# A change to a kernel

A Trainium2 kernel in Tile. Each change is traced through the code before it is run; then its result is given, and at the end why.

## The inputs

From the reference program:

~~~python
D_MODEL = 1024
BATCH = 1
SEQ = 512
DEPTH = 2
DEC_BATCH = 8
DEC_SEQ = 16
PAST_LEN = 128
CHUNK = 64
N_MIXERS = 2
N_RET_LAYERS = (DEPTH + 1) // 2
N_SGU_LAYERS = DEPTH // 2
RET_HEADS = 4
RET_DK = D_MODEL // RET_HEADS
RET_DV = 2 * RET_DK
RET_QK = RET_HEADS * RET_DK
RET_V = RET_HEADS * RET_DV
ROPE_BASE = 10000.0
SGU_CHUNK = 128
SGU_GROUPS = 4
SGU_D = 3 * D_MODEL
SGU_DG = SGU_D // SGU_GROUPS
FFN_D = 2816
CONV_W = 3
EPS = 1e-6
kernel_name = "hybrid_retention_sgu_convffn_stream_step"
_first_inputs = setup_inputs
_narrow_inputs = setup_inputs
~~~

The reference program's inputs, by name, type and shape:

~~~text
x_prompt: float32 [1, 512, 1024]
x_sample: float32 [8, 16, 1024]
state_ret: float32 [1, 8, 4, 256, 512]
state_ffn_conv: float32 [2, 8, 2, 5632]
c_prompt: float32 [1, 1024]
c_sample: float32 [8, 1024]
w_ada: float32 [2, 1024, 6144]
b_ada: float32 [2, 6144]
norm_mix_g: float32 [2, 1024]
norm_ffn_g: float32 [2, 1024]
ret_w_in: float32 [1, 1024, 6144]
ret_gn_g: float32 [1, 2048]
ret_w_out: float32 [1, 2048, 1024]
sgu_w_in: float32 [1, 1024, 6144]
sgu_ln_g: float32 [1, 3072]
sgu_ln_b: float32 [1, 3072]
sgu_w_s: float32 [1, 4, 128, 128]
sgu_b_s: float32 [1, 4, 128]
sgu_w_out: float32 [1, 3072, 1024]
ffn_w_up: float32 [2, 1024, 5632]
ffn_conv_w: float32 [2, 3, 5632]
ffn_conv_b: float32 [2, 5632]
ffn_w_down: float32 [2, 2816, 1024]
final_g: float32 [1024]
~~~

## The kernel

This version passes the check below. Parts that the changes do not touch are left out, as marked.

~~~python
from contextlib import ExitStack
import numpy as np
import concourse.bacc as bacc
import concourse.bass as bass
import concourse.tile as tile
from concourse import mybir
from concourse.bass_utils import run_bass_kernel_spmd
from concourse.masks import make_identity
F32 = mybir.dt.float32
F32R = mybir.dt.float32r
I32 = mybir.dt.int32
ACT = mybir.ActivationFunctionType
ALU = mybir.AluOpType
PSUM = bass.MemoryType.PSUM
DRAM = bass.MemoryType.DRAM
D = 1024
KD = 8
SEQ = 512
NB = 8
T = 16
NA, NBH = 384, 256
R = 640
NSEQ = 9
HEADS = 4
DK, DV = 256, 512
SGU = 3072
FFN = 2816
NF = 22
EPS = 1e-6
CH = 64
class Trunk:
    def __init__(self, ctx, tc, io):
        self.tc, self.nc, self.io, self.ctx = tc, tc.nc, io, ctx
        self.const = ctx.enter_context(tc.tile_pool(name="const", bufs=1))
        self.xp = ctx.enter_context(tc.tile_pool(name="xp", bufs=1))
        self.wp = ctx.enter_context(tc.tile_pool(name="wp", bufs=4))
        self.hp = ctx.enter_context(tc.tile_pool(name="hp", bufs=16))
        self.tp = ctx.enter_context(tc.tile_pool(name="tp", bufs=2))
        self.ps = ctx.enter_context(tc.tile_pool(name="ps", bufs=6, space=PSUM))
        self.todo = []
        self.ahead = []
        self.acc = [None, None]
        self.rate = 1
        self.rates = []
        self.dr = ctx.enter_context(tc.tile_pool(name="dr", bufs=2, space=DRAM))
    def bank(self, name="pb"):
        return self.ps.tile([128, 512], F32, tag="b", name=name, bufs=6)
    def sbank(self, name="sb"):
        return self.ps.tile([128, 512], F32, tag="s", name=name, bufs=2)
    def mm(self, out, l, r, start, stop):
        self.last_mm = self.nc.tensor.matmul(out, l, r, start=start, stop=stop).ins
    def split_w(self, src, kt, cols, eng=None):
        n = kt * cols
        self.trickle(self.rates.pop(0) if self.rates else self.rate)
        raw = self.ahead.pop(0) if self.ahead else self.load_w(src, kt, cols)
        hi = self.wp.tile([128, 1024], F32R, tag="wh", name="wh")
        lo = self.wp.tile([128, 1024], F32R, tag="wl", name="wl")
        self.nc.scalar.copy(hi[:, :n], raw[:, :n])
        (eng or self.nc.vector).tensor_tensor(lo[:, :n], raw[:, :n], hi[:, :n].bitcast(F32), op=ALU.subtract)
        v = lambda t: t[:, :n].rearrange("p (k c) -> p k c", k=kt)
        return v(hi), v(lo)
    def load_w(self, src, kt, cols):
        n = kt * cols
        raw = self.wp.tile([128, 1024], F32, tag="wr", name="wr", bufs=3)
        self.nc.sync.dma_start(
            raw[:, :n].rearrange("p (k c) -> p k c", k=kt), src.rearrange("(k p) c -> p k c", p=128)
        )
        return raw
    def preload(self, src, kt, cols):
        self.ahead.append(self.load_w(src, kt, cols))
    def w8(self, w, c0, cols=256):
        out = []
        for kh in range(2):
            hi, lo = self.split_w(w[kh * 512:(kh + 1) * 512, c0:c0 + cols], 4, cols)
            out += [(hi[:, k], lo[:, k]) for k in range(4)]
        return out
    def rstd(self, out, v, n):
        nc, p = self.nc, self.tp
        sh = p.tile([128, n], I32, tag="rs0", name="rs0")
        nc.vector.tensor_scalar(sh, v.bitcast(I32), 1, None, op0=ALU.logical_shift_right)
        sd = p.tile([128, n], I32, tag="rs1", name="rs1")
        nc.vector.tensor_scalar(sd, sh, -1, 0x5F3759DF, op0=ALU.mult, op1=ALU.add)
        c = sd.bitcast(F32)
        for i in range(3):
            a = p.tile([128, n], F32, tag="rsa", name="rsa")
            nc.vector.tensor_tensor(a, c, c, op=ALU.mult)
            b = p.tile([128, n], F32, tag="rsb", name="rsb")
            nc.vector.scalar_tensor_tensor(b, a, -0.5, v, op0=ALU.mult, op1=ALU.mult)
            o = out if i == 2 else p.tile([128, n], F32, tag=f"rsc{i}", name="rsc")
            nc.vector.scalar_tensor_tensor(o, b, 1.5, c, op0=ALU.add, op1=ALU.mult)
            c = o
    def mm3(self, out, w, h, start, stop):
        self.mm(out, w[0], h[0], start, False)
        self.mm(out, w[0], h[1], False, False)
        self.mm(out, w[1], h[0], False, stop)
    def mm3_ws(self, pA, pB, w, h, start, stop):
        whi, wlo = w
        hAh, hAl, hBh, hBl = h
        self.mm(pA, whi, hAh, start, False)
        self.mm(pB, whi, hBh, start, False)
        self.mm(pA, whi, hAl, False, False)
        self.mm(pB, whi, hBl, False, False)
        self.mm(pA, wlo, hAh, False, stop)
        self.mm(pB, wlo, hBh, False, stop)
    def setup(self):
        nc, io, const = self.nc, self.io, self.const
        self.ident = const.tile([128, 128], F32, name="ident")
        make_identity(nc, self.ident)
        self.ones = const.tile([128, 128], F32, name="ones")
        nc.vector.memset(self.ones, 1.0)
        self.xA = [self.xp.tile([128, NA], F32, name=f"xA{d}") for d in range(KD)]
        self.xB = [self.xp.tile([128, NBH], F32, name=f"xB{d}") for d in range(KD)]
        self.mod = [const.tile([128, 48, NSEQ], F32, name=f"mod{l}") for l in range(2)]
        self.sT = const.tile([128, KD, 32], F32, name="sT")
        flat = lambda a: a.rearrange("l c -> (l c)")
        rows = [
            (["ba0", "ba1"], flat(io["b_ada"]), 48),
# ... lines 118 to 126 left out
        self.vec = const.tile([128, nt * 128], F32, name="vec")
        self.vcol = {}
        with self.tc.tile_pool(name="setup", bufs=1, reuse_waits="tile") as sp:
            crow = sp.tile([32, D], F32, name="crow")
            nc.vector.memset(crow, 0.0)
            nc.sync.dma_start(crow[0:1, :], io["c_prompt"])
            nc.sync.dma_start(crow[1:9, :], io["c_sample"])
            vr = [sp.tile([128, 128], F32, name=f"vr{i}") for i in range(nt)]
            if total % 128:
                nc.gpsimd.memset(vr[-1], 0.0)
            r0 = 0
            for names, src, each in rows:
# ... lines 139 to 142 left out
                while done < n:
                    t, p0 = divmod(r0 + done, 128)
                    m = min(n - done, 128 - p0)
                    nc.gpsimd.dma_start(
                        vr[t][p0:p0 + m, :],
                        src[done * 128:(done + m) * 128].rearrange("(r c) -> r c", c=128),
# ... lines 149 to 151 left out
            xr = [sp.tile([128, D], F32, name=f"xr{b}") for b in range(5)]
            def load_x(b):
                src = io["x_prompt"][0, b * 128:(b + 1) * 128, :] if b < 4 else io["x_sample"].rearrange("b t d -> (b t) d")
                nc.sync.dma_start(xr[b], src)
            def turn_x(half):
                for d in range(KD):
                    pb = self.bank()
                    b0, nb = ((0, 3), (3, 2))[half]
                    for b in range(nb):
                        nc.tensor.transpose(pb[:, b * 128:(b + 1) * 128], xr[b0 + b][:, d * 128:(d + 1) * 128], self.ident)
                    if half == 0:
                        nc.vector.tensor_copy(self.xA[d], pb[:, :NA])
                    else:
                        nc.scalar.copy(self.xB[d], pb[:, :NBH])
                    self.square(half, d, half == 0)
# ... lines 167 to 170 left out
            for k in range(KD):
                nc.tensor.transpose(pb[:, k * 32:(k + 1) * 32], crow[:, k * 128:(k + 1) * 128], self.ident[:32, :32])
            nc.vector.tensor_copy(self.sT.rearrange("p k s -> p (k s)"), pb[:, :256])
            def turn_vec(i):
                pb = self.sbank()
                nc.tensor.transpose(pb[:, :128], vr[i], self.ident)
                nc.vector.tensor_copy(self.vec[:, i * 128:(i + 1) * 128], pb[:, :128])
            turn_x(0)
# ... lines 179 to 181 left out
            def lazy(dp):
                if dp == 1:
                    for i in range(2):
                        self.preload(w[0:512, i * D:i * D + 256], 4, 256)
                    load_x(3)
                    load_x(4)
                if dp == 2:
                    turn_x(1)
                    self.preload(w[512:1024, 0:256], 4, 256)
                if dp == 0:
                    turn_vec(0)
                self.ada_pair(dp, sp)
            def after(h, d0):
                if d0 % 4 == 0:
                    for i in range(2):
                        hi, lo = self.split_w(w[d0 * 128:(d0 + 4) * 128, i * D:i * D + 256], 4, 256, nc.gpsimd if d0 == 0 else None)
                        ws[i] += [(hi[:, k], lo[:, k]) for k in range(4)]
                if not first:
                    first.extend(self.bank("pA") for _ in range(4))
# ... lines 201 to 205 left out
                if d0 == 4:
                    with self.tc.issue_after(self.last_mm):
                        for i in range(1, nt):
                            turn_vec(i)
# ... lines 210 to 214 left out
    def ada_pair(self, dp, pool):
        nc, io = self.nc, self.io
        pb = self.bank("pada")
        for part, j0 in enumerate((8 + 2 * dp, 2 * dp)):
            raw = pool.tile([128, KD, 256], F32, tag="wide", name="wide", bufs=4)
            nc.sync.dma_start(raw, io["w_ada"][0, :, j0 * 128:(j0 + 2) * 128].rearrange("(k p) c -> p k c", p=128))
            for k in range(KD):
                v = raw[:, k].rearrange("p (j c q) -> p j c q", c=4, q=32)
                for c in range(4):
                    nc.tensor.matmul(
                        pb[32 * c:32 * c + 32, part * 64:(part + 1) * 64], self.sT[:, k, :], v[:, :, c, :],
                        start=(k == 0 and part == 0), stop=(k == KD - 1 and part == 1), skip_group_check=True,
                    )
        sb = self.tp.tile([128, 128], F32, tag="t2", name="adas", bufs=3)
        nc.scalar.copy(sb, pb[:, :128])
        tr = self.tp.tile([128, 4, 32], F32, tag="t2", name="adat", bufs=3)
        nc.vector.transpose(tr.rearrange("p j s -> p (j s)"), sb)
        for part, j0 in enumerate((8 + 2 * dp, 2 * dp)):
            nc.vector.tensor_tensor(
                self.mod[0][:, j0:j0 + 2, :], tr[:, 2 * part:2 * part + 2, 0:NSEQ],
                self.col("ba0", j0, 2).unsqueeze(2).to_broadcast([128, 2, NSEQ]), op=ALU.add,
            )
    def col(self, name, i, n=1):
        c = self.vcol[name] + i
        return self.vec[:, c:c + n]
    def ada(self, l, m):
        nc, io = self.nc, self.io
        box = []
        def step(k, hf):
            if not box:
                box.append(self.bank("pada"))
            mult(box[0], load(k, hf), k, hf)
        def load(k, hf):
            raw = self.wp.tile([128, 1024], F32, tag="wr", name="wa", bufs=3)
            c0 = m * 2048 + hf * 1024
            nc.sync.dma_start(raw, io["w_ada"][l, k * 128:(k + 1) * 128, c0:c0 + 1024])
            return raw
        def mult(pb, raw, k, hf):
            v = raw.rearrange("p (j c q) -> p j c q", c=4, q=32)
            for c in range(4):
                nc.tensor.matmul(
                    pb[32 * c:32 * c + 32, hf * 256:(hf + 1) * 256], self.sT[:, k, :], v[:, :, c, :],
                    start=(k == 0 and hf == 0), stop=(k == KD - 1 and hf == 1), skip_group_check=True,
                )
            if k == KD - 1 and hf == 1:
                sb = self.tp.tile([128, 512], F32, tag="t2", name="adas", bufs=3)
                nc.scalar.copy(sb, pb)
                tr = self.tp.tile([128, 16, 32], F32, tag="t2", name="adat", bufs=3)
# ... lines 263 to 268 left out
                )
        return [lambda k=k, hf=hf: step(k, hf) for k in range(KD) for hf in range(2)]
    def trickle(self, n):
        for _ in range(min(n, len(self.todo))):
            self.todo.pop(0)()
    def square(self, half, d, quick=False):
        nc = self.nc
        x = (self.xA, self.xB)[half][d]
        n = (NA, NBH)[half]
        if d == 0:
            self.acc[half] = self.tp.tile([128, n], F32, tag=f"acc{half}", name="acc", bufs=1)
            nc.scalar.activation(self.acc[half], x, ACT.Square)
            return
        sq = self.hp.tile([128, n], F32, tag="h1", name="sq") if half else self.tp.tile([128, n], F32, tag="n", name="sq", bufs=4)
        nc.scalar.activation(sq[:, :n], x, ACT.Square)
        eng = nc.vector if d == KD - 1 or quick else nc.gpsimd
        eng.tensor_tensor(self.acc[half], self.acc[half], sq[:, :n], op=ALU.add)
    def norm_rstd(self, half):
# ... lines 287 to 290 left out
        for b in range(nb):
            self.mm(pb[:, 2 * b:2 * b + 2], acc[:, b * 128:(b + 1) * 128], self.ones[:, 0:2], True, True)
        v = self.tp.tile([128, nb], F32, tag="nv", name="nv")
        nc.vector.tensor_scalar(
            v, pb[:, 0:2 * nb].rearrange("p (b two) -> p b two", two=2)[:, :, 0], 1.0 / D, EPS, op0=ALU.mult, op1=ALU.add
        )
        rs = self.tp.tile([128, nb], F32, tag="nrs", name="nrs")
        self.rstd(rs, v, nb)
        return rs, nb
    def norm(self, l, which, lazy=None, after=None):
# ... lines 301 to 305 left out
        Am = self.tp.tile([128, KD, NSEQ], F32, tag="Am", name="Am")
        def scale(d0, n):
            nc.vector.scalar_tensor_tensor(
                Am[:, d0:d0 + n], mod[:, base + 8 + d0:base + 8 + d0 + n, :], 1.0,
                g[:, d0:d0 + n].unsqueeze(2).to_broadcast([128, n, NSEQ]), op0=ALU.add, op1=ALU.mult,
            )
        if lazy is None:
            scale(0, KD)
        sh = lambda d: mod[:, base + d, :]
        early = {}
        def ready(half):
            rs, nb = self.norm_rstd(half)
            dg = self.tp.tile([128, 3, 128], F32, tag="t2", name="dg", bufs=3)
            nc.vector.tensor_tensor(
                dg[:, :nb, :],
                self.ident.unsqueeze(1).to_broadcast([128, nb, 128]),
                rs.unsqueeze(2).to_broadcast([128, nb, 128]),
                op=ALU.mult,
            )
            early[half] = dg, nb
        def spread(half):
            dg, nb = early[half]
            n = nb * 128
            pr = self.sbank("pR")
            self.mm(pr[:, :n], self.ones, dg[:, :nb, :].rearrange("p b c -> p (b c)"), True, True)
            early[half] = nb, n, pr
        def emit(half):
# ... lines 333 to 337 left out
            for d in range(KD):
# ... lines 339 to 346 left out
                u = self.tp.tile([128, NA], F32, tag="n", name="nu", bufs=4)
                nc.vector.tensor_tensor(u[:, :n], pr[:, :n], x, op=ALU.mult)
                f = self.tp.tile([128, NA], F32, tag="n", name="nf", bufs=4)
# ... lines 350 to 356 left out
                if half == 1:
                    us = u[:, 128:256].rearrange("p (b t) -> p b t", t=T)
                    fs = f[:, 128:256].rearrange("p (b t) -> p b t", t=T)
                    bc = lambda a: a[:, 1:NSEQ].unsqueeze(2).to_broadcast([128, NB, T])
                    eng = nc.vector if d in (0, 4) else nc.gpsimd
                    eng.tensor_tensor(us, us, bc(Am[:, d]), op=ALU.mult)
                    eng.tensor_tensor(fs, us, bc(sh(d)), op=ALU.add)
                hi = self.hp.tile([128, n], F32R, tag=f"h{half}", name="hi")
                lo = self.hp.tile([128, n], F32R, tag=f"h{half}", name="lo")
                nc.scalar.copy(hi, f[:, :n])
                eng = nc.vector if half == 1 or d in (0, 5) else nc.gpsimd
                eng.tensor_tensor(lo, f[:, :n], hi.bitcast(F32), op=ALU.subtract)
                res[d][2 * half] = hi
                res[d][2 * half + 1] = lo
                if after is not None and half == 0 and d == 7:
                    spread(1)
                    after(res, 6)
        return res, emit
    def residual(self, l, gbase, d, pA, pB, final):
        self.residual_a(l, gbase, d, pA, final)
        self.residual_b(l, gbase, d, pB, final)
    def residual_a(self, l, gbase, d, pA, final=True):
        g = self.mod[l][:, gbase + d, :]
        self.nc.vector.scalar_tensor_tensor(self.xA[d], pA[:, :NA], g[:, 0:1], self.xA[d], op0=ALU.mult, op1=ALU.add)
        if final:
            self.square(0, d)
    def residual_b(self, l, gbase, d, pB, final=True):
        nc = self.nc
        g = self.mod[l][:, gbase + d, :]
        nc.vector.scalar_tensor_tensor(
            self.xB[d][:, :128], pB[:, :128], g[:, 0:1], self.xB[d][:, :128], op0=ALU.mult, op1=ALU.add
        )
        t = self.tp.tile([128, 128], F32, tag="rest", name="rest")
        nc.vector.tensor_tensor(
            t.rearrange("p (b t) -> p b t", t=T),
            pB[:, 128:256].rearrange("p (b t) -> p b t", t=T),
            g[:, 1:NSEQ].unsqueeze(2).to_broadcast([128, NB, T]),
            op=ALU.mult,
        )
        nc.vector.tensor_tensor(self.xB[d][:, 128:], self.xB[d][:, 128:], t, op=ALU.add)
        if final:
            self.square(1, d)
    def hrow(self, h, k, rb):
        if rb < 3:
            return h[k][0][:, rb * 128:(rb + 1) * 128], h[k][1][:, rb * 128:(rb + 1) * 128]
        return h[k][2][:, (rb - 3) * 128:(rb - 2) * 128], h[k][3][:, (rb - 3) * 128:(rb - 2) * 128]
    def proj_rows(self, h, w, rb):
        pb = self.bank("prow")
        for k in range(KD):
            hh, hl = self.hrow(h, k, rb)
            whi, wlo = w[k]
            self.mm(pb[:, :256], hh, whi, k == 0, False)
            self.mm(pb[:, :256], hh, wlo, False, False)
            self.mm(pb[:, :256], hl, whi, False, k == KD - 1)
        return pb
    def proj_cols(self, h, w, i):
        pA, pB = self.bank("pA"), self.bank("pB")
        for k in range(KD):
            whi, wlo = w[k]
            s = slice(i * 128, (i + 1) * 128)
            self.mm3_ws(pA[:, :NA], pB[:, :NBH], (whi[:, s], wlo[:, s]), h[k], k == 0, k == KD - 1)
        return pA, pB
    def proj_half(self, h, w, i, half):
        n = (NA, NBH)[half]
        pb = self.bank(("pA", "pB")[half])
        s = slice(i * 128, (i + 1) * 128)
        for k in range(KD):
            whi, wlo = w[k]
            self.mm3(pb[:, :n], (whi[:, s], wlo[:, s]), h[k][2 * half:2 * half + 2], k == 0, k == KD - 1)
        return pb
    def proj_set(self, h, ws, split):
        tiles = [(w, i) for w in ws for i in range(2)]
        if not split:
            return [self.proj_cols(h, w, i) for w, i in tiles]
        return [[self.proj_half(h, w, i, half) for w, i in tiles] for half in range(2)]
    def retention(self, l, h, mid):
        nc, io = self.nc, self.io
        with ExitStack() as ctx:
            rp = ctx.enter_context(self.tc.tile_pool(name="rp", bufs=1, reuse_waits="tile"))
            cos = rp.tile([128, R], F32, name="cos")
            sin = rp.tile([128, R], F32, name="sin")
            kdt = rp.tile([128, HEADS, 5], F32, name="kdt")
            qdt = rp.tile([128, HEADS, T], F32, name="qdt")
            nc.sync.dma_start(cos, io["t_cos"])
            nc.sync.dma_start(sin, io["t_sin"])
            nc.sync.dma_start(kdt, io["t_kd"])
            nc.sync.dma_start(qdt, io["t_qd"])
            qd = rp.tile([128, 2, NB, 32], F32, name="qd")
            nc.gpsimd.memset(qd, 0.0)
            self.rp, self.cos, self.sin, self.kdt, self.qdt, self.qd = rp, cos, sin, kdt, qdt, qd
            qk = self.ret_first(h)
            for hd in range(HEADS):
                last = hd == HEADS - 1
                box = []
                v = self.ret_v(h, hd, lambda: box.append(self.ret_prep(hd, qk)))
                o = self.ret_inner(hd, qk, v, box[0])
                self.ret_gate(h, hd, o, last)
# ... lines 454 to 462 left out
    def ret_first(self, h):
        out = []
        ws, pa = self.first
        for p in pa:
            r = [self.rp.tile([128, R], F32, tag="qk", name="qk", bufs=4) for _ in range(2)]
            self.rotate(r, p, 0)
            out.append(r)
        for w, r in zip(ws, out):
            self.rotate(r, [self.proj_half(h, w, i, 1) for i in range(2)], 1)
        return out
    def ret_qk(self, h, base, hd):
        w = self.w8(self.io["ret_w_in"][0], base + hd * DK)
        p1 = self.proj_cols(h, w, 0)
        p2 = self.proj_cols(h, w, 1)
        r = [self.rp.tile([128, R], F32, tag="qk", name="qk", bufs=4) for _ in range(2)]
        for hf in range(2):
            self.rotate(r, (p1[hf], p2[hf]), hf)
        return r
    def rotate(self, r, p, hf):
        nc = self.nc
        c0, n = ((0, NA), (NA, NBH))[hf]
        a, b = p[0][:, :n], p[1][:, :n]
        cs, sn = self.cos[:, c0:c0 + n], self.sin[:, c0:c0 + n]
        for dst, x, y, op in ((r[0], cs, sn, ALU.subtract), (r[1], sn, cs, ALU.add)):
            t0 = self.tp.tile([128, NA], F32, tag="n", name="rt", bufs=4)[:, :n]
            t1 = self.tp.tile([128, NA], F32, tag="n", name="rt", bufs=4)[:, :n]
            nc.vector.tensor_tensor(t0, a, x, op=ALU.mult)
            nc.vector.tensor_tensor(t1, b, y, op=ALU.mult)
            nc.gpsimd.tensor_tensor(dst[:, c0:c0 + n], t0, t1, op=op)
    def ret_v(self, h, hd, between):
        nc, rp = self.nc, self.rp
        big = rp.tile([128, 10 * DV], F32R, tag="vy", name="v", bufs=1)
        vhi = [big[:, rb * DV:(rb + 1) * DV] for rb in range(5)]
        vlo = [big[:, (5 + rb) * DV:(6 + rb) * DV] for rb in range(5)]
        for e in range(2):
            w = self.w8(self.io["ret_w_in"][0], 2 * D + hd * DV + e * 256)
            es = slice(e * 256, (e + 1) * 256)
            for rb in range(5):
# ... lines 501 to 506 left out
    def ret_probs(self, hd, dtab, pb, n, c0):
        nc, rp = self.nc, self.rp
        pr = self.tp.tile([128, SEQ], F32, tag="t2", name="pr", bufs=3)
        ph = self.tp.tile([128, SEQ], F32R, tag="t2", name="ph", bufs=3)
        pl = self.tp.tile([128, SEQ], F32R, tag="t2", name="pl", bufs=3)
        nc.vector.tensor_tensor(pr[:, :n], pb[:, :n], dtab[:, c0:c0 + n], op=ALU.mult)
        nc.scalar.copy(ph[:, :n], pr[:, :n])
        nc.vector.tensor_tensor(pl[:, :n], pr[:, :n], ph[:, :n].bitcast(F32), op=ALU.subtract)
        return ph, pl
    def ret_keys(self, hd, k, dt, sk):
        nc, rp = self.nc, self.rp
        khi = rp.tile([128, 5, 128], F32R, tag="kd", name="khi", bufs=2)
        klo = rp.tile([128, 5, 128], F32R, tag="kd", name="klo", bufs=2)
        for half, nb in ((4, 1), (0, 4)):
            pk = self.sbank("pk")
            for b in range(nb):
                nc.tensor.transpose(
                    pk[:, b * 128:(b + 1) * 128], k[dt][:, (half + b) * 128:(half + b + 1) * 128], self.ident
                )
            for b in range(nb):
# ... lines 527 to 532 left out
        for s, a in enumerate((khi, khi, klo)):
            nc.sync.dma_start(sk[dt, :, s], a[:, 4, :].bitcast(F32))
        return khi, klo
    def ret_prep(self, hd, qk):
        nc, io, rp = self.nc, self.io, self.rp
        q, k = qk
        dtab = rp.tile([128, R], F32, tag="dtab", name="dtab", bufs=1)
        nc.sync.dma_start(dtab, io["t_d"][hd])
        for dt in range(2):
            for par in range(2):
                ov = self.qd[:, dt].rearrange("p (b two) c -> p two b c", two=2)[:, par, :, 16 * par:16 * par + 16]
                iv = q[dt][:, SEQ:].rearrange("p (b two t) -> p two b t", two=2, t=T)[:, par]
                nc.vector.tensor_tensor(ov, iv, self.qdt[:, hd].unsqueeze(1).to_broadcast([128, 4, T]), op=ALU.mult)
        ps = self.sbank("psc")
        for dt in range(2):
            self.mm(ps[:, :128], k[dt][:, SEQ:], q[dt][:, SEQ:], dt == 0, dt == 1)
        probs = self.ret_probs(hd, dtab, ps, 128, SEQ)
        sk = self.dr.tile([2, NB, 3, T, 128], F32, tag="sk", name="sk")
        return dtab, probs, sk, self.ret_keys(hd, k, 0, sk)
    def ret_inner(self, hd, qk, v, prep):
        nc, io, rp = self.nc, self.io, self.rp
        q, k = qk
        vhi, vlo = v
        dtab, (ph, pl), sk, keys = prep
        o = [rp.tile([128, DV], F32, tag="o", name="o", bufs=5) for _ in range(5)]
        sv = self.dr.tile([NB, 3, T, DV], F32, tag="sv", name="sv")
        for s, a in enumerate((vhi, vlo, vhi)):
            nc.sync.dma_start(sv[:, s], a[4].bitcast(F32))
        pos = self.bank("pos")
        self.mm(pos, ph[:, :128], vhi[4], True, False)
        self.mm(pos, ph[:, :128], vlo[4], False, False)
        self.mm(pos, pl[:, :128], vhi[4], False, True)
        for dt in range(2):
            khi, klo = keys if dt == 0 else self.ret_keys(hd, k, 1, sk)
            pS = self.sbank("pS")
            n = 0
            for j in range(4):
                for a, b in ((khi, vhi[j]), (khi, vlo[j]), (klo, vhi[j])):
                    self.mm(pS, a[:, j, :], b, n == 0, n == 11)
                    n += 1
            so = rp.tile([128, DV], F32, tag="s0", name="so", bufs=5)
            nc.scalar.copy(so, pS)
            nc.sync.dma_start(io["ret_prompt"][0, 0, hd, dt * 128:(dt + 1) * 128, :], so)
        gam = np.float64(np.float32(1.0) - np.float32(2.0) ** np.float32(-5 - hd))
        g16 = float(np.float32(np.exp(T * np.log(gam))))
        st = {}
        for rnd in range(4):
            par, dt = divmod(rnd, 2)
            s0 = []
            for i in range(4):
                t = rp.tile([128, DV], F32, tag="s0", name="s0", bufs=5)
                nc.sync.dma_start(t, io["state_ret"][0, 2 * i + par, hd, dt * 128:(dt + 1) * 128, :])
                s0.append(t)
            for i in range(4):
                nc.tensor.matmul(
                    pos[32 * i:32 * i + 32, :], self.qd[:, dt, 2 * i + par, :], s0[i], start=False, stop=True,
                    skip_group_check=True,
                )
            for pair in range(2):
                if dt == 0:
                    if pair == 0:
                        stt = rp.tile([112, 2, DK + DV], F32R, tag="st", name="st", bufs=1)
                    st[pair] = stt[64 * pair:64 * pair + 48]
                    pick = lambda a: a.rearrange("(p q two) s t e -> p two (s t) q e", two=2, q=2)[pair, par]
                    for d2 in range(2):
                        nc.sync.dma_start(st[pair][:, :, d2 * 128:(d2 + 1) * 128].bitcast(F32), pick(sk[d2]))
                    nc.sync.dma_start(st[pair][:, :, DK:].bitcast(F32), pick(sv))
                for i in range(2):
                    b = 2 * (2 * pair + i) + par
                    t = s0[2 * pair + i]
                    pb = self.sbank("psn")
                    self.mm(pb, st[pair][:, i, dt * 128:(dt + 1) * 128], st[pair][:, i, DK:], True, True)
                    nc.vector.scalar_tensor_tensor(t, t, g16, pb, op0=ALU.mult, op1=ALU.add)
                    nc.sync.dma_start(io["ret_sample"][0, b, hd, dt * 128:(dt + 1) * 128, :], t)
            i = rnd
            ps = self.sbank("psc")
            qs = slice(i * 128, (i + 1) * 128)
            for j in range(i, -1, -1):
                dl = slice((i - j) * 128, (i - j + 1) * 128)
                for d2 in range(2):
                    self.mm(ps[:, dl], k[d2][:, j * 128:(j + 1) * 128], q[d2][:, qs], d2 == 0, d2 == 1)
            ph, pl = self.ret_probs(hd, dtab, ps, (i + 1) * 128, 0)
            po = self.sbank("po")
            n = 0
            for j in range(i, -1, -1):
                dl = slice((i - j) * 128, (i - j + 1) * 128)
                for a, b in ((ph, vhi[j]), (ph, vlo[j]), (pl, vhi[j])):
                    self.mm(po, a[:, dl], b, n == 0, n == 3 * i + 2)
                    n += 1
            nc.scalar.copy(o[i], po)
            if i == 3:
                nc.scalar.copy(o[4], pos)
            if i == 2:
                self.group_norm(o, 0, 3)
        self.group_norm(o, 3, 2)
        return o
    def group_norm(self, o, r0, nr):
        nc, rp = self.nc, self.rp
        mv = rp.tile([128, 3, 2], F32, tag="mv", name="mv", bufs=2)
        for i in range(nr):
            st6 = rp.tile([128, 6], F32, tag="st6", name="st6", bufs=2)
            nc.vector.bn_stats(st6, o[r0 + i])
            nc.vector.bn_aggr(mv[:, i], st6)
        vv = rp.tile([128, nr], F32, tag="gv", name="gv", bufs=2)
        nc.vector.tensor_scalar(vv, mv[:, :nr, 1], EPS, None, op0=ALU.add)
        rs = rp.tile([128, nr], F32, tag="grs", name="grs", bufs=2)
        self.rstd(rs, vv, nr)
        for i in range(nr):
            nc.vector.tensor_scalar(
                o[r0 + i], o[r0 + i], mv[:, i, 0:1], rs[:, i:i + 1], op0=ALU.subtract, op1=ALU.mult
            )
    def ret_gate(self, h, hd, o, last):
        nc, rp = self.nc, self.rp
        c0 = 4 * D + hd * DV
        order = [(e, rb) for e in range(2) for rb in range(5)]
        if last:
            order = [(e, rb) for e in range(2) for rb in range(3)] + [(e, rb) for e in range(2) for rb in (3, 4)]
        w = {}
        for n, (e, rb) in enumerate(order):
            if e not in w:
                w[e] = self.w8(self.io["ret_w_in"][0], c0 + e * 256)
            pb = self.proj_rows(h, w[e], rb)
            if n < 3:
                if n == 0:
                    more = self.tp.tile([128, 2 * NF * 18], F32, tag="cs", name="sgs", bufs=1)
                sg = more[:, n * 256:(n + 1) * 256]
            elif n < 5:
                sg = self.tp.tile([128, (NA, NBH)[n - 3]], F32, tag=f"acc{n - 3}", name="sga", bufs=1)[:, :256]
            else:
                sg = rp.tile([128, 256], F32, tag="sg", name="sg", bufs=5)
            nc.scalar.activation(sg, pb[:, :256], ACT.Silu)
            es = slice(e * 256, (e + 1) * 256)
            eng = nc.vector if rb > 2 else nc.gpsimd
            eng.tensor_tensor(o[rb][:, es], o[rb][:, es], sg, op=ALU.mult)
    def ret_turn(self, hd, o):
        nc, rp = self.nc, self.rp
        big = rp.tile([128, 8, R], F32R, tag="vy", name="yT", bufs=1)
        yT = [[None] * 4 for _ in range(4)]
        def turn(hf):
            b0, nb = ((0, 3), (3, 2))[hf]
            n = nb * 128
            c0 = b0 * 128
            for ft in range(4):
                gn = self.col("gn", hd * 4 + ft)
                pt = self.sbank("pyT")
                for b in range(nb):
                    nc.tensor.transpose(pt[:, b * 128:(b + 1) * 128], o[b0 + b][:, ft * 128:(ft + 1) * 128], self.ident)
                yh, yl = big[:, 2 * ft, c0:c0 + n], big[:, 2 * ft + 1, c0:c0 + n]
                nc.scalar.activation(yh, pt[:, :n], ACT.Copy, scale=gn)
                nc.vector.scalar_tensor_tensor(
                    yl, pt[:, :n], gn, yh.bitcast(F32), op0=ALU.mult, op1=ALU.subtract
# ... lines 684 to 686 left out
    def ret_out(self, l, hd, yT, turn, mid):
        w_out = self.io["ret_w_out"][0]
        wp = lambda dp: self.split_w(w_out[hd * DV:(hd + 1) * DV, dp * 256:(dp + 1) * 256], 4, 256)
        if mid is None:
            for dp in range(4):
                whi, wlo = wp(dp)
                for i in range(2):
                    pA, pB = self.bank("pxA"), self.bank("pxB")
                    s = slice(i * 128, (i + 1) * 128)
                    for ft in range(4):
                        self.mm3_ws(pA[:, :NA], pB[:, :NBH], (whi[:, ft, s], wlo[:, ft, s]), yT[ft], ft == 0, ft == 3)
                    self.residual(l, 16, 2 * dp + i, pA, pB, False)
            return
        ws = [wp(dp) for dp in range(4)]
        for hf, fin in ((0, self.residual_a), (1, self.residual_b)):
            n = (NA, NBH)[hf]
# ... lines 703 to 712 left out
    def down(self, l, gbase, w, tiles, mid):
        nk = len(tiles)
        def parts(kk, halves):
            out = []
            for hf in halves:
                c0, n = ((0, NA), (NA, NBH))[hf]
                hi = self.hp.tile([128, n], F32R, tag=f"h{hf}", name="ghi")
                lo = self.hp.tile([128, n], F32R, tag=f"h{hf}", name="glo")
                src = tiles[kk][:, c0:c0 + n]
                self.nc.scalar.copy(hi, src)
                self.nc.vector.tensor_tensor(lo, src, hi.bitcast(F32), op=ALU.subtract)
                out += [hi, lo]
            return out
        for d0, nd in ((0, 2), (2, 3), (5, 3)):
# ... lines 727 to 730 left out
            for k0, kn in blocks[:len(blocks) - len(tail)]:
# ... lines 732 to 737 left out
                for i, d in order:
# ... lines 739 to 743 left out
                    if k0 + i == nk - 1:
                        self.residual(l, gbase, d0 + d, pA, pB, True)
            if not tail:
                continue
            held = []
            for k0, kn in tail:
                whi, wlo = self.split_w(w[k0 * 128:(k0 + kn) * 128, d0 * 128:(d0 + nd) * 128], kn, nd * 128)
                for i in range(kn):
                    held.append((k0 + i, whi[:, i], wlo[:, i], parts(k0 + i, (0, 1))))
            for hf, fin in ((0, self.residual_a), (1, self.residual_b)):
                n = (NA, NBH)[hf]
                head, end = held[:-2], held[-2:]
                order = [(x, d) for x in head for d in range(nd)] + [(x, d) for d in range(nd) for x in end]
                for (kk, whi, wlo, p), d in order:
                    s = slice(d * 128, (d + 1) * 128)
                    self.mm3(acc[d][hf][:, :n], (whi[:, s], wlo[:, s]), p[2 * hf:2 * hf + 2], False, kk == nk - 1)
                    if kk == nk - 1:
                        fin(l, gbase, d0 + d, acc[d][hf])
                if hf == 0:
                    mid()
    def conv_buf(self, f, pool, stT):
        nc = self.nc
        b = pool.tile([128, 2 + SEQ + NB * (T + 2)], F32, tag="up", name="up", bufs=4)
        bs = b[:, 2 + SEQ:].rearrange("p (b t) -> p b t", t=T + 2)
        nc.gpsimd.memset(b[:, 0:2], 0.0)
        nc.gpsimd.tensor_copy(bs[:, :, 0:2], stT[:, f, :].rearrange("p (b t) -> p b t", t=2))
        return b
    def conv_a(self, l, f, pA, b, c):
        nc = self.nc
        nc.scalar.copy(b[:, 2:2 + NA], pA[:, :NA])
        nc.scalar.activation(c[:, :NA], pA[:, :NA], ACT.Identity, bias=self.col(f"cb{l}", f), scale=self.col(f"cw{l}2", f))
    def conv_b(self, l, f, pB, b, c, cs):
# ... lines 776 to 781 left out
        for j in (1, 0):
            wj = self.col(f"cw{l}{j}", f)
            nc.vector.scalar_tensor_tensor(cp, b[:, j:j + SEQ], wj, cp, op0=ALU.mult, op1=ALU.add)
            nc.vector.scalar_tensor_tensor(cq, bs[:, :, j:j + T], wj, cq, op0=ALU.mult, op1=ALU.add)
        nc.gpsimd.tensor_copy(cs[0][:, f, :].rearrange("p (b t) -> p b t", t=2), bs[:, :, T:T + 2])
        nc.gpsimd.tensor_copy(cs[1][:, f, :], b[:, SEQ:SEQ + 2])
    def ffn(self, l, h, emit, mid):
        nc, io = self.nc, self.io
# ... lines 790 to 798 left out
        with self.tc.tile_pool(name="fp", bufs=1, reuse_waits="tile") as fp:
            stT = fp.tile([128, 2 * NF, 16], F32, name="stT")
            cs = self.tp.tile([128, 2 * NF * 18], F32, tag="cs", name="cs", bufs=1)
            cs = (cs[:, :704].rearrange("p (f c) -> p f c", c=16), cs[:, 704:].rearrange("p (f c) -> p f c", c=2))
            src = io["state_ffn_conv"][l].rearrange("b t (f p) -> f (b t) p", p=128)
            sr = fp.tile([128, 6, 128], F32, name="sr")
            for s in range(6):
                nc.sync.dma_start(sr[:16 * min(8, 2 * NF - 8 * s), s, :], src[8 * s:min(2 * NF, 8 * s + 8)])
            for s0 in (0, 3):
                pb = self.sbank("pst")
                w = min(3 * 128, 2 * NF * 16 - s0 * 128)
                for s in range(s0, s0 + 3):
                    n = 16 * min(8, 2 * NF - 8 * s)
                    nc.tensor.transpose(pb[:, (s - s0) * 128:(s - s0) * 128 + n], sr[:n, s, :], self.ident[:n, :n])
                nc.vector.tensor_copy(stT.rearrange("p f c -> p (f c)")[:, s0 * 128:s0 * 128 + w], pb[:, :w])
            g = []
            for c in range(NF // 2):
                fs = [2 * c, 2 * c + 1, NF + 2 * c, NF + 2 * c + 1]
                dst = [fp.tile([128, R], F32, tag="g", name="g", bufs=NF) for _ in range(2)]
                g += dst
                dst = dst + [fp.tile([128, R], F32, tag="cv", name="cv", bufs=2) for _ in range(2)]
                def done(j):
                    if j < 2:
                        nc.scalar.activation(dst[j], dst[j], ACT.Silu)
                    else:
                        nc.gpsimd.tensor_tensor(dst[j - 2], dst[j - 2], dst[j], op=ALU.mult)
                if c == 0:
                    ws = w_head
# ... lines 827 to 844 left out
    def conv_out(self, l):
        nc, io = self.nc, self.io
# ... lines 847 to 849 left out
        for s, f0, nf in [(0, i, min(8, 2 * NF - i)) for i in range(0, 2 * NF, 8)] + [(1, 0, 2 * NF)]:
            c = (16, 2)[s]
            n = nf * c
            pb = self.sbank("pcs")
            nc.tensor.transpose(pb[:n, :128], flat[s][:, f0 * c:f0 * c + n], self.ident)
            co = self.tp.tile([128, 128], F32, tag="t2", name="co", bufs=3)
            nc.vector.tensor_copy(co[:n], pb[:n, :128])
            nc.sync.dma_start(dst[s][f0:f0 + nf], co[:n])
    def sgu(self, l, h, emit, mid):
        nc, io = self.nc, self.io
        w_in, w_out = io["sgu_w_in"][0], io["sgu_w_out"][0]
        GR = 4
# ... lines 862 to 864 left out
        for i in range(2):
            for k in range(KD):
                for rb in range(3):
                    hh, hl = self.hrow(h, k, rb)
                    whi, wlo = w_head[i][k]
                    for n, (a, b) in enumerate(((hh, whi), (hh, wlo), (hl, whi))):
                        nc.tensor.matmul(
                            head[rb][:, i * 256:(i + 1) * 256], a, b, start=(k == i == n == 0),
                            stop=(k == KD - 1 and i == 1 and n == 2), skip_group_check=True,
                        )
        with self.tc.tile_pool(name="gp", bufs=1, reuse_waits="tile") as gp:
            wr = self.tp.tile([128, GR, 128], F32, tag="t2", name="wsr", bufs=3)
            nc.sync.dma_start(wr, io["sgu_w_s"][0].rearrange("g p s -> p g s"))
            nc.gpsimd.memset(wr[0:CH, :, CH:], 0.0)
            wT = gp.tile([128, GR, 256], F32, name="wT")
            nc.gpsimd.memset(wT[:, :, 128:], 0.0)
            pb = self.sbank("pws")
            for g in range(GR):
                nc.tensor.transpose(pb[:, g * 128:(g + 1) * 128], wr[:, g, :], self.ident)
            nc.vector.tensor_copy(wT[:, :, :128], pb.rearrange("p (g c) -> p g c", g=GR))
            for b in range(NB):
                nc.sync.dma_start(
                    wT[T * b:T * b + T, :, 128 + T * b:128 + T * b + T], wT[0:T, :, 0:T]
                )
            BS = gp.tile([128, GR, 128], F32, name="BS")
            nc.sync.dma_start(BS, io["sgu_b_s"][0].partition_broadcast(128))
            NC = SGU // 256
            stats = gp.tile([128, 5, 2 * NC, 6], F32, name="stats")
            v = []
            for c in range(0, NC, 2):
                vt = [[gp.tile([128, 5, 128], F32, tag="vy", name="vt", bufs=2 * NC + 2) for _ in range(2)] for _ in range(2)]
# ... lines 896 to 910 left out
            mv = gp.tile([128, 5, 2], F32, name="mvs")
            for rb in range(5):
                nc.vector.bn_aggr(mv[:, rb], stats[:, rb].rearrange("p c s -> p (c s)"))
            vv = gp.tile([128, 5], F32, name="vvs")
            nc.vector.tensor_scalar(vv, mv[:, :, 1], EPS, None, op0=ALU.add)
            rs = gp.tile([128, 5], F32, name="rss")
            self.rstd(rs, vv, 5)
            ys = []
            def product(ft):
                c, i = divmod(ft, 2)
                if i == 0:
                    self.w_u = self.w8(w_in, c * 256)
                    self.lgb = gp.tile([128, 256], F32, tag="lgb", name="lgb", bufs=1)
                    self.lbb = gp.tile([128, 256], F32, tag="lbb", name="lbb", bufs=1)
                    cs = slice(c * 256, (c + 1) * 256)
                    nc.gpsimd.dma_start(self.lgb, io["sgu_ln_g"][0, cs].partition_broadcast(128))
                    nc.gpsimd.dma_start(self.lbb, io["sgu_ln_b"][0, cs].partition_broadcast(128))
                pA, pB = self.proj_cols(h, self.w_u, i)
                u = gp.tile([128, R], F32, tag="vy", name="u", bufs=2 * NC + 2)
# ... lines 930 to 933 left out
                for rb in range(5):
                    nc.vector.tensor_scalar(
                        vt[:, rb, :], vt[:, rb, :], mv[:, rb, 0:1], rs[:, rb:rb + 1], op0=ALU.subtract, op1=ALU.mult
                    )
                nc.gpsimd.tensor_tensor(vt, vt, self.lgb[:, ci].unsqueeze(1).to_broadcast([128, 5, 128]), op=ALU.mult)
                nc.gpsimd.tensor_tensor(vt, vt, self.lbb[:, ci].unsqueeze(1).to_broadcast([128, 5, 128]), op=ALU.add)
                nc.gpsimd.dma_start(
                    io["sgu_v"].rearrange("n b t c -> (n b t) c")[:, ft * 128:(ft + 1) * 128], vt[:, 4, :]
                )
                return u, vt
            def mix(ft, u, vt):
                g = ft // 6
                mA, mB = self.sbank("mA"), self.sbank("mB")
                for rb in range(5):
                    dst = mA[:, rb * 128:(rb + 1) * 128] if rb < 3 else mB[:, (rb - 3) * 128:(rb - 2) * 128]
                    self.mm(dst, vt[:, rb, :], wT[:, g, 128 * (rb == 4):128 * (rb == 4) + 128], True, True)
                bs = BS[:, g, :]
                ma = self.tp.tile([128, NA], F32, tag="n", name="ma", bufs=4)
# ... lines 952 to 956 left out
                mb = self.tp.tile([128, NA], F32, tag="n", name="mb", bufs=4)
# ... lines 958 to 962 left out
                nc.vector.tensor_tensor(u[:, NA:], u[:, NA:], mb[:, :NBH], op=ALU.mult)
                ys.append(u)
            pend = None
            for ft in range(2 * NC):
# ... lines 967 to 972 left out
    def final(self, half):
        nc, io = self.nc, self.io
# ... lines 975 to 977 left out
        for d in range(KD):
            t = self.hp.tile([128, nb * 128], F32, tag=f"h{half}", name="xs")
            nc.scalar.activation(t, (self.xA if half == 0 else self.xB)[d], ACT.Copy, scale=self.col("fg", d))
            xs.append(t)
        for q in range(2):
            for b in range(nb):
                pb = self.bank("pf") if half else self.sbank("pf")
                for i in range(4):
                    nc.tensor.transpose(pb[:, i * 128:(i + 1) * 128], xs[4 * q + i][:, b * 128:(b + 1) * 128], self.ident)
                if half and b:
                    yo = self.wp.tile([128, 1024], F32, tag="wr", name="yo", bufs=3)[:, :512]
                else:
                    yo = self.tp.tile([128, 512], F32, tag="t2", name="yo", bufs=3)
# ... lines 991 to 996 left out
                dst = io["y_prompt"][0, rb * 128:(rb + 1) * 128, qs] if rb < 4 else io["y_sample"].rearrange("b t d -> (b t) d")[:, qs]
                nc.sync.dma_start(dst, yo)
    def run(self):
        h = self.setup()
# ... lines 1001 to 1003 left out
        def follow(l, which):
            def mid():
                if l == 2:
                    self.final(0)
                    return
                nxt[:] = self.norm(l, which)
                nxt[1](0)
            return mid
# ... lines 1012 to 1017 left out
def _tables():
# ... lines 1019 to 1021 left out
    pos = np.concatenate([np.arange(SEQ, dtype=f), np.tile(f(128) + np.arange(T, dtype=f), NB)])
# ... lines 1023 to 1027 left out
    qd = np.zeros((128, HEADS, T), np.float64)
# ... lines 1029 to 1031 left out
        same = (col[None, :] // CH) == (s[:, None] // CH)
# ... lines 1033 to 1045 left out
_OUT = [
# ... lines 1047 to 1050 left out
def kernel(**inputs):
    nc = bacc.Bacc("TRN2", target_bir_lowering=False, num_devices=1)
    arrays, io = {}, {}
    for name, a in list(inputs.items()) + list(_tables().items()):
        a = np.ascontiguousarray(a)
        arrays[f"in_{name}"] = a
        io[name] = nc.dram_tensor(f"in_{name}", a.shape, mybir.dt.from_np(a.dtype), kind="ExternalInput").ap()
    for name, shape in _OUT:
        io[name] = nc.dram_tensor(f"out_{name}", shape, F32, kind="ExternalOutput").ap()
# ... lines 1060 to 1065 left out
~~~

## The check

Each version is built for the chip and then run in the instruction-level simulator with its race detector on. The run must end, and the outputs must be finite and agree with the reference within bounds. A version can fail by a data race, a semaphore race, a deadlock, NaN or inf, wrong values, a read of memory that it has not written, or a refusal by the build. The simulator fills memory that was never written with NaN and refuses most reads of bytes that still belong to an earlier tile. Tile gives a tile its slot at its first write; tiles of one tag take their slots in the order in which the code first writes them, while other ready work may be reordered; a deadlock over slots is found when the kernel is built. The race detector takes semaphore waits and drains, with what follows from them, as order. Queue order serves between TensorE's matmuls and transposes, except in the row-tile case below; on another engine it does not order a compute instruction's write after an earlier compute instruction's read, whatever the distance. It also counts as data races, when nothing orders them, two engines on one PSUM bank and 32-partition quadrant, reads included; two matmuls from different row tiles of one tiling mode into one bank and quadrant; and two Pool instructions in which different Q7 cores both read or both write the same 16 partitions, the cores being counted from each operand's start partition. A wait on an engine's compute instruction covers its earlier compute instructions. Most reads of SBUF or PSUM bytes last written under another tensor's name are refused, padding included.

## Change 1, to the kernel above

~~~diff
--- before.py
+++ after.py
@@ -54,7 +54,7 @@
         self.trickle(self.rates.pop(0) if self.rates else self.rate)
         raw = self.ahead.pop(0) if self.ahead else self.load_w(src, kt, cols)
         hi = self.wp.tile([128, 1024], F32R, tag="wh", name="wh")
-        lo = self.wp.tile([128, 1024], F32R, tag="wl", name="wl")
+        lo = self.wp.tile([128, 1024], F32R, tag="wl", name="wl", bufs=3)
         self.nc.scalar.copy(hi[:, :n], raw[:, :n])
         (eng or self.nc.vector).tensor_tensor(lo[:, :n], raw[:, :n], hi[:, :n].bitcast(F32), op=ALU.subtract)
         v = lambda t: t[:, :n].rearrange("p (k c) -> p k c", k=kt)
@@ -386,7 +386,7 @@
         nc.vector.scalar_tensor_tensor(
             self.xB[d][:, :128], pB[:, :128], g[:, 0:1], self.xB[d][:, :128], op0=ALU.mult, op1=ALU.add
         )
-        t = self.tp.tile([128, 128], F32, tag="rest", name="rest")
+        t = self.tp.tile([128, 128], F32, tag="rest", name="rest", bufs=1)
         nc.vector.tensor_tensor(
             t.rearrange("p (b t) -> p b t", t=T),
             pB[:, 128:256].rearrange("p (b t) -> p b t", t=T),
@@ -570,7 +570,7 @@
                 for a, b in ((khi, vhi[j]), (khi, vlo[j]), (klo, vhi[j])):
                     self.mm(pS, a[:, j, :], b, n == 0, n == 11)
                     n += 1
-            so = rp.tile([128, DV], F32, tag="s0", name="so", bufs=5)
+            so = self.tp.tile([128, DV], F32, tag="t2", name="so", bufs=3)
             nc.scalar.copy(so, pS)
             nc.sync.dma_start(io["ret_prompt"][0, 0, hd, dt * 128:(dt + 1) * 128, :], so)
         gam = np.float64(np.float32(1.0) - np.float32(2.0) ** np.float32(-5 - hd))
@@ -578,14 +578,12 @@
         st = {}
         for rnd in range(4):
             par, dt = divmod(rnd, 2)
-            s0 = []
-            for i in range(4):
-                t = rp.tile([128, DV], F32, tag="s0", name="s0", bufs=5)
-                nc.sync.dma_start(t, io["state_ret"][0, 2 * i + par, hd, dt * 128:(dt + 1) * 128, :])
-                s0.append(t)
+            s4 = rp.tile([128, 4, DV], F32, tag="s0", name="s0", bufs=2)
+            part = lambda a: a[0].rearrange("(i two) h d e -> two h d i e", two=2)[par, hd, dt * 128:(dt + 1) * 128]
+            nc.sync.dma_start(s4, part(io["state_ret"]))
             for i in range(4):
                 nc.tensor.matmul(
-                    pos[32 * i:32 * i + 32, :], self.qd[:, dt, 2 * i + par, :], s0[i], start=False, stop=True,
+                    pos[32 * i:32 * i + 32, :], self.qd[:, dt, 2 * i + par, :], s4[:, i], start=False, stop=True,
                     skip_group_check=True,
                 )
             for pair in range(2):
@@ -598,12 +596,11 @@
                         nc.sync.dma_start(st[pair][:, :, d2 * 128:(d2 + 1) * 128].bitcast(F32), pick(sk[d2]))
                     nc.sync.dma_start(st[pair][:, :, DK:].bitcast(F32), pick(sv))
                 for i in range(2):
-                    b = 2 * (2 * pair + i) + par
-                    t = s0[2 * pair + i]
+                    t = s4[:, 2 * pair + i]
                     pb = self.sbank("psn")
                     self.mm(pb, st[pair][:, i, dt * 128:(dt + 1) * 128], st[pair][:, i, DK:], True, True)
                     nc.vector.scalar_tensor_tensor(t, t, g16, pb, op0=ALU.mult, op1=ALU.add)
-                    nc.sync.dma_start(io["ret_sample"][0, b, hd, dt * 128:(dt + 1) * 128, :], t)
+            nc.gpsimd.dma_start(part(io["ret_sample"]), s4)
             i = rnd
             ps = self.sbank("psc")
             qs = slice(i * 128, (i + 1) * 128)
@@ -659,7 +656,7 @@
             elif n < 5:
                 sg = self.tp.tile([128, (NA, NBH)[n - 3]], F32, tag=f"acc{n - 3}", name="sga", bufs=1)[:, :256]
             else:
-                sg = rp.tile([128, 256], F32, tag="sg", name="sg", bufs=5)
+                sg = rp.tile([128, 256], F32, tag="sg", name="sg", bufs=4)
             nc.scalar.activation(sg, pb[:, :256], ACT.Silu)
             es = slice(e * 256, (e + 1) * 256)
             eng = nc.vector if rb > 2 else nc.gpsimd
~~~

### Trace

1. The hunks, in order.
- `split_w`: tag `wl` goes from the pool's 4 slots to `bufs=3`; `wh` keeps 4, `wr` keeps 3.
- `residual_b`: tag `rest` goes from 2 slots to 1.
- `ret_inner`, `so`: moves from `rp` tag `s0` to `tp` tag `t2`, 3 slots, shape [128, 512] F32.
- `ret_inner`, state load: four [128, 512] tiles with 5 slots become one `s4` [128, 4, 512] with 2 slots, loaded by one DMA.
- `pos` matmul: moving operand becomes `s4[:, i]`.
- State update: `t = s4[:, 2 * pair + i]`; eight per-round stores become one `nc.gpsimd.dma_start(part(io["ret_sample"]), s4)`.
- `ret_gate`: tag `sg` goes from 5 slots to 4.

2. Indices of the new DMA. `a[0]` has axes (b, h, d, e) with 8, 4, 256, 512. `"(i two) h d e -> two h d i e"` with `two=2` gives b = 2i + two. Indexing `[par, hd, dt*128:(dt+1)*128]` leaves [128, 4, 512], the shape of `s4`. The old load used `2 * i + par`, the same b. The old store used b = 2(2·pair + i) + par with tile 2·pair + i, which is slice j = 2·pair + i and b = 2j + par. Round 0 (par 0, dt 0) touches b 0, 2, 4, 6; round 3 (par 1, dt 1) touches b 1, 3, 5, 7, rows 128 to 255. Values agree. Dim 0 is the partition on the SBUF side and e is contiguous; F32 to F32 involves no cast, so either queue is legal.

3. Order around `s4`. The `pos` matmuls read each slice, `scalar_tensor_tensor(t, t, g16, pb, ...)` rewrites it on Vector, and the Pool DMA reads all four. All are accesses to a Tile tile, so the semaphores are generated from the read and write history. The slot of round 2 is that of round 0, whose last reader is the round 0 store, written earlier in the code. No cycle arises; the next head's rounds 0 and 1 follow in the same way.

4. Does `so` in `t2` close a slot cycle? `ret_probs` in `ret_prep` takes three `t2` tiles: `pr`, `ph`, `pl`. `pr` is done once `pl` is computed; `ph` and `pl` are done after the three `pos` matmuls, which stand before the `pS` loop. The two `so` tiles need only those releases. Round 0's new `pr`, `ph`, `pl` need releases of the old ones and of the `so` stores, all earlier. The 2 KiB size equals the tag's maximum. Closed by `self.mm(pos, pl[:, :128], vhi[4], False, True)` preceding `so`.

5. `rest` with one slot: `t` is written and read by consecutive Vector operations; the reader is the following add, so the next call waits only on earlier work. `sg` with 4: each is written by `activation` and read by the `tensor_tensor` after it. Both close.

6. Space in retention, in bytes.
- `const`: 512 + 512 + 3456 + 1024 + `vec`. `nt` is in left-out lines; 4 is an estimate, giving 2048. Sum 7552.
- `xp` 20480; `wp` 12288 + 16384 + 12288 = 40960; `hp` 24576 + 16384 = 40960.
- `tp`: `t2` 6144, `n` 6144, `cs` 3168, `acc` 2560, `Am` 576, small tags about 512, `rest` 512: 19616.
- `rp`: tables and `qd` 7520, `qk` 10240, `vy` 20480, `kd` 5120, `dtab` 2560, `o` 10240, `s0` 16384, `st` 6144, `sg` 4096, small 256: 83040.

The total is about 212608. The Trainium skill's SBUF page gives roughly 208 KiB usable, 212992. The change adds 6144 − 4096 − 512 − 1024 = 512. It appears to fit, with little to spare and with unseen lines in `setup` and `retention`.

7. `wl` with 3 slots: how many `lo` tiles live together? In `setup`, `after` runs `if d0 % 4 == 0: for i in range(2): hi, lo = self.split_w(...)` and appends to `ws[i]`. At d0 = 0: lo1 (i=0, k 0 to 3) and lo2 (i=1, k 0 to 3). At d0 = 4: lo3 (i=0, k 4 to 7) and lo4 (i=1, k 4 to 7). `ret_first` takes `ws, pa = self.first` and calls `self.proj_half(h, w, i, 1)` for each w, which reads `w[k]` for all eight k. So lo1 and lo2 are read again after lo3 and lo4 are written. Four are live in code order; three slots exist.

8. Can reordering save it? lo4's first write needs a free slot. lo1 is freed only by w0's half-1 matmuls, which need lo1, lo3 and the half-1 operands `h[k][2]`, `h[k][3]`, but not lo4. If these could run first, lo4 would get its slot. Banks: four `pA` of `first` are held, leaving 2 of 6 for w0's two outputs, so banks alone need not block it.

9. Where do the half-1 operands come from? `emit` with half 1 reads `pr`, the bank written by `spread(1)`, an `sbank("pR")`. That call stands at `d == 7`, just before `after(res, 6)`, while `after(h, 4)` comes earlier (its call sits in left-out lines of `emit`). Inside `after`, `if d0 == 4: with self.tc.issue_after(self.last_mm): for i in range(1, nt): turn_vec(i)` writes `sbank` tiles by a transpose held behind `self.last_mm`. `sbank` is tag `s`, first written in code order, so `pR` of half 1 comes after the `turn_vec` banks.

10. Which matmul is `last_mm`? The matmul lines of `after` are left out, but it is the latest `self.mm` before that point. The four `pA` banks are for both weight sets, and at d0 = 4 the last product is naturally of w1 with k ≥ 4. Under that reading it needs lo4, directly or as a later matmul in an accumulating group. The chain is: lo4 waits for lo1's release; lo1 waits for w0's half-1 matmuls; these wait for `emit(1)`, for `spread(1)`'s bank, for `turn_vec`, for `last_mm`, for lo4. That is a cycle.

11. Even without that edge, the shortage recurs. `ret_out` has `ws = [wp(dp) for dp in range(4)]`, four `lo` tiles, then `for hf, fin in ((0, self.residual_a), (1, self.residual_b))` uses all weights twice. The fourth `lo` waits for the first's half-1 use, written after the whole of half 0. Whether `mid` blocks the half-1 matmuls is in left-out lines. In `sgu`, `w_head[0]` and `w_head[1]` are again four `lo` tiles; whether the first is read after the `head` loop is also unseen.

12. Weighing. The state DMA, `so`, `rest` and `sg` close; space is tight but fits on the estimate. The fault met first is the three-slot `wl` tag against four weight tiles held from `after` to `ret_first`, with the in-order tag `s` and `issue_after` removing the escape by reordering. The left-out matmul lines leave some doubt. The forecast is a slot deadlock found when the kernel is built.

Verdict before the run: it deadlocks (chance of passing: 14 in 100).

### Result

The version deadlocked.

~~~text
DeadlockException: Deadlock detected!
Tile wl_752 (needed by I-754, InstTensorTensor from kernel.py::59) is waiting for a slot of tag 'wl' (without tag= or offset=, a tile's tag is its name) of pool 'wp' (bufs=3); all of that tag's slots are held by wl_416, wl_420, wl_746.
Tile wr_1082 (needed by I-1083, InstDMACopy from kernel.py::65) is waiting for a slot of tag 'wr' (without tag= or offset=, a tile's tag is its name) of pool 'wp' (bufs=3); all of that tag's slots are held by wa_1070, wa_1076, wr_749.
If the tiles on a line above must be live at the same time, raise bufs= for their tag or give some of them another tag.
  line 1057, in kernel: with tile.TileContext(nc) as tc:
~~~

## Trying a fix

Steps 7 and 8 found it: wl_416, wl_420 and wl_746 are lo1 to lo3, wl_752 is lo4, and wr_749 is likely lo4's unreleased raw tile. Tag `wl` needs its fourth slot; one `s0` slot pays for the 4096 bytes.

~~~diff
--- before.py
+++ after.py
@@ -55,5 +55,5 @@
         raw = self.ahead.pop(0) if self.ahead else self.load_w(src, kt, cols)
         hi = self.wp.tile([128, 1024], F32R, tag="wh", name="wh")
-        lo = self.wp.tile([128, 1024], F32R, tag="wl", name="wl", bufs=3)
+        lo = self.wp.tile([128, 1024], F32R, tag="wl", name="wl")
         self.nc.scalar.copy(hi[:, :n], raw[:, :n])
         (eng or self.nc.vector).tensor_tensor(lo[:, :n], raw[:, :n], hi[:, :n].bitcast(F32), op=ALU.subtract)
@@ -579,5 +579,5 @@
         for rnd in range(4):
             par, dt = divmod(rnd, 2)
-            s4 = rp.tile([128, 4, DV], F32, tag="s0", name="s0", bufs=2)
+            s4 = rp.tile([128, 4, DV], F32, tag="s0", name="s0", bufs=1)
             part = lambda a: a[0].rearrange("(i two) h d e -> two h d i e", two=2)[par, hd, dt * 128:(dt + 1) * 128]
             nc.sync.dma_start(s4, part(io["state_ret"]))
~~~

Four slots hold all four `lo` tiles, also in `ret_out`. With `s0` at 2 slots the estimate would be 216704 bytes, over 212992; with one it is 208512, which is 3584 below the passing kernel. Each `s4` load now waits for the previous round's store, written earlier in the code, so no slot cycle follows. The remaining risk is a fault of the merged DMAs or of `so` in `t2` that the deadlock hid. Chance of passing: 88 in 100.

The patched version passed the check.

The run confirms that four `wl` slots with one `s0` slot build and compute correctly; it was not made on a chip. The patch cures the fault. It gives up the lowered `wl` count and the overlap of one round's state load with the previous round's work. The need for the `s0` cut rests on step 6's estimate with a guessed `nt`; two slots were not tested. Tiles of two states each, [128, 2, 512], in three slots would take 12288 bytes.

## Why change 1 failed

The rule comes from the check's text and the message: a tile gets its slot at its first write, and a tag whose slots are all held makes the next tile wait. Before the change `wl` took the pool's `bufs=4`, one slot for each `lo` tile that `after` keeps for `ret_first`. Which edge stops the first weight's half-1 matmuls from running early is not named; the connecting lines are left out.

On a chip. The build stops while the instructions are being ordered, so no program exists and nothing reaches a chip.

The trace in hindsight. The forecast before the first run was right, and step 7 decided it: four live `lo` tiles against three slots. Step 1 miscounts one item: the old code made four stores per round (two pairs of two tiles), not eight; the verdict does not rest on it. Steps 9 and 10 rest on left-out lines of `emit` and `after`; the message names neither `last_mm` nor a bank of tag `s`, so that chain stays likely. Step 11's shortages in `ret_out` and `sgu` were not reached by the failing build; the patched version has four `wl` slots there too. Step 6 used an estimated `nt`, and the message says nothing of space. The merged state DMAs, `so` in `t2`, `rest` and `sg` passed together with it.

To carry over. When a change lowers `bufs` on a shared weight tag, count the tiles kept in lists until their last read, here across `after` and `ret_first`, and ask whether the first tile's last read can run before the tile that lacks a slot is written. When the slot is given back, recount the space that its removal had paid for.
